# A change to a kernel

A Trainium2 kernel in Tile for eight cores. Each change is traced through the code before it is run; then its result is given, and at the end why.

## The inputs

From the reference program:

~~~python
D_MODEL = 2048
BATCH = 1
SEQ = 256
DEPTH = 1
MLA_HEADS = 8
MLA_Q_RANK = 512
MLA_KV_RANK = 256
MLA_NOPE_DIM = 128
MLA_ROPE_DIM = 64
MLA_V_DIM = 128
MLA_QK_DIM = MLA_NOPE_DIM + MLA_ROPE_DIM
MLA_Q_BLOCK = 128
MOBA_HEADS = 8
MOBA_HEAD_DIM = 128
MOBA_BLOCK = 256
MOBA_TOPK = 3
MOBA_Q_CHUNK = 32
MLA_WIDTH = MLA_HEADS * MLA_V_DIM
MOBA_WIDTH = MOBA_HEADS * MOBA_HEAD_DIM
MIX_WIDTH = MLA_WIDTH + MOBA_WIDTH
IN_SPLITS = (MLA_Q_RANK, MLA_KV_RANK, MLA_ROPE_DIM, MOBA_WIDTH, MOBA_WIDTH, MOBA_WIDTH)
IN_PROJ_DIM = sum(IN_SPLITS)
FFN_DIM = 5632
ROPE_THETA = 10000.0
NORM_EPS = 1e-6
NEG_INF = -1e30
kernel_name = "hymba_mla_moba_macaron_block"
_drawn_inputs = setup_float32
def setup_float32(seed: int = 0) -> dict:
    key = jax.random.key(0)
    ks = jax.random.split(key, 24)
    def w(k, fan_in, fan_out):
        return jax.random.normal(k, (DEPTH, fan_in, fan_out), jnp.float32) * fan_in ** -0.5
    def g(k, n):
        return 1.0 + 0.02 * jax.random.normal(k, (DEPTH, n), jnp.float32)
    return {
        "x": jax.random.normal(ks[0], (BATCH, SEQ, D_MODEL), jnp.float32),
        "ffn1_pre_g": g(ks[1], D_MODEL),
        "ffn1_w_gate": w(ks[2], D_MODEL, FFN_DIM),
        "ffn1_w_up": w(ks[3], D_MODEL, FFN_DIM),
        "ffn1_w_down": w(ks[4], FFN_DIM, D_MODEL),
        "ffn1_post_g": g(ks[5], D_MODEL),
        "mix_pre_g": g(ks[6], D_MODEL),
        "w_in": w(ks[7], D_MODEL, IN_PROJ_DIM),
        "mla_q_norm_g": g(ks[8], MLA_Q_RANK),
        "mla_kv_norm_g": g(ks[9], MLA_KV_RANK),
        "mla_w_uq": w(ks[10], MLA_Q_RANK, MLA_HEADS * MLA_QK_DIM),
        "mla_w_ukv": w(ks[11], MLA_KV_RANK, MLA_HEADS * (MLA_NOPE_DIM + MLA_V_DIM)),
        "mla_out_g": g(ks[12], MLA_WIDTH),
        "moba_out_g": g(ks[13], MOBA_WIDTH),
        "w_out": w(ks[14], MIX_WIDTH, D_MODEL),
        "mix_post_g": g(ks[15], D_MODEL),
        "ffn2_pre_g": g(ks[16], D_MODEL),
        "ffn2_w_gate": w(ks[17], D_MODEL, FFN_DIM),
        "ffn2_w_up": w(ks[18], D_MODEL, FFN_DIM),
        "ffn2_w_down": w(ks[19], FFN_DIM, D_MODEL),
        "ffn2_post_g": g(ks[20], D_MODEL),
    }
def setup_float32(seed=0):
    import zlib
    import numpy as np
    out = dict(_drawn_inputs(seed))
    spreads = {}
    factors = {'ffn1_pre_g': 3.056,
     'ffn1_post_g': 4.423,
     'mla_q_norm_g': 6.387,
     'mla_kv_norm_g': 4.056,
     'mla_out_g': 22.667,
     'moba_out_g': 21.73,
     'mix_post_g': 10.629,
     'ffn2_pre_g': 19.875,
     'ffn2_post_g': 35.069}
    for name, (base, spread) in spreads.items():
        noise = np.random.default_rng([zlib.crc32(name.encode()), seed]).standard_normal(out[name].shape)
        drawn = base * np.exp(spread * noise) if base else spread * noise
        out[name] = __import__('jax').numpy.asarray(drawn.astype(out[name].dtype))
    for name, factor in factors.items():
        out[name] = (out[name] * factor).astype(out[name].dtype)
    return out
def setup_inputs():
    return {k: jnp.asarray(v).astype(jnp.bfloat16) for k, v in setup_float32(0).items()}
~~~

## The kernel

This version passes the check below. Parts that the changes do not touch are left out, as marked.

~~~python
import contextlib
import heapq
import math
import numpy as np
import ml_dtypes
from concourse import mybir
import concourse.bass as bass
BF = mybir.dt.bfloat16
F16 = mybir.dt.float16
F32 = mybir.dt.float32
I32 = mybir.dt.int32
AF = mybir.ActivationFunctionType
# ... lines 13 to 15 left out
EPS = 1e-6
# ... lines 17 to 32 left out
def _consts():
    ident = np.eye(128, dtype=np.float32)
# ... lines 35 to 45 left out
    cb = np.concatenate([ident, rot, kst, mask, dup], axis=1).astype(ml_dtypes.bfloat16)
# ... lines 47 to 55 left out
    c2, s2 = tables(64)
    cf = np.concatenate([c1, s1, blk, m16, np.concatenate([c2, s2], axis=0)], axis=1)
    return cb, cf.astype(np.float32)
class _Sched:
# ... lines 60 to 65 stand in the diff
    def signal(self, key, t):
# ... lines 67 to 77 stand in the diff
                    break
                if k == "S":
                    self.signal(v, t)
                    continue
                if k == "E":
                    if v in self.ev:
                        if self.ev[v] <= t:
                            continue
                        t = self.ev[v]
# ... lines 87 to 92 stand in the diff
                    t += v
                else:
                    s = max(t, self.free[k])
                    self.free[k] = s + v
# ... lines 97 to 103 stand in the diff
    cb_d = nc.inline_tensor(cb_np, "c_bf")
    cf_d = nc.inline_tensor(cf_np, "c_f32")
    pid = nc.sync.partition_id()
    E = mybir.EngineType
    with contextlib.ExitStack() as st:
        st.enter_context(tc.manual_schedule(engines={E.PE, E.Activation, E.DVE, E.Pool, E.SP}))
        wp = st.enter_context(tc.sbuf_pool(name="w", bufs=1))
        ap = st.enter_context(tc.sbuf_pool(name="a", bufs=2))
        pp = st.enter_context(tc.psum_pool(name="ps", bufs=5))
        def big(h, name):
            return pp.tile([128, 512], F32, name=f"{name}_{h}", tag="big", bufs=4)
        def T(h, shape, dt, name, tag, bufs):
            return ap.tile(shape, dt, name=f"{name}_{h}", tag=f"{tag}_{h}", bufs=bufs)
        def misc(h, shape, dt, name):
            return pp.tile(shape, dt, name=f"{name}_{h}", tag=f"misc_{h}", bufs=2)
        chain = []
        def load(out, in_, ahead=6):
            i = nc.sync.dma_start(out=out, in_=in_)
            if len(chain) >= ahead:
                tc.add_manual_dep(
                    i.ins, chain[-ahead].ins.name,
                    mybir.DependencyInfo(mybir.DependencyClass.Sync, mybir.DependencyReason.DATA),
                    reason="dma throttle")
            chain.append(i)
            return i
# ... lines 129 to 131 left out
        YR = [wp.tile([128, 256], F16, name=f"YR_{h}") for h in range(2)]
        b16 = lambda t: t[:, 0:1024].bitcast(BF)
        h16 = lambda t: t[:, 0:1024].bitcast(F16)
# ... lines 135 to 137 left out
        HT = [S1[h][:].bitcast(F16).rearrange("p (r f) -> p r f", r=8) for h in range(2)]
        U1 = [h16(S2[h]).rearrange("p (r f) -> p r f", r=8) for h in range(2)]
        U2f = [S2[h][:].rearrange("p (r f) -> p r f", r=8) for h in range(2)]
        U2 = [S2[h][:].bitcast(F16).rearrange("p (t k) -> p t k", k=18) for h in range(2)]
        OG = [b16(S2[h]).rearrange("p (r f) -> p r f", r=8) for h in range(2)]
        cb = wp.tile([128, 640], BF, name="cb")
# ... lines 144 to 153 stand in the diff
                gs.append(wp.tile([128, 704], BF, name=f"g{n}_{k}", tag="wgu", bufs=37))
                us.append(wp.tile([128, 704], BF, name=f"u{n}_{k}", tag="wgu", bufs=37))
            for k in range(12):
                ds.append(dz[k // 6] if k % 6 == 5 else wp.tile([128, 1024], BF, name=f"d{n}_{k}", tag="wd", bufs=16))
            return gs, us, ds
        dz = [wp.tile([128, 1024], BF, name=f"dz{i}") for i in range(2)]
        for t in dz:
            nc.gpsimd.memset(t[64:128, :], 0.0)
        W1 = ffn_weights(1)
        W2 = ffn_weights(2)
        def load_gu(n, W, k, ahead=6):
# ... lines 165 to 167 left out
        def load_d(n, W, i, ahead=6):
# ... lines 169 to 192 left out
        for nm in ("ffn1_post_g", "mix_pre_g"):
# ... lines 194 to 211 left out
        for nm in ("mix_post_g", "ffn2_pre_g"):
# ... lines 213 to 217 left out
        for i in range(4):
            load(w_o[:, i * 4:(i + 1) * 4, :], ins["w_out"][0, i * 512:(i + 1) * 512, :].rearrange("(k p) f -> p k f", p=128), LATE)
# ... lines 220 to 224 left out
        S = _Sched()
        nc.scalar.preload_act_table_set("natural_log_exp_and_others")
        P = lambda d, l=0.2: ("P", d, l)
        V = lambda d, l=0.13: ("V", d, l)
        A = lambda d, l=0.13: ("A", d, l)
        X = lambda d: ("X", d)
# ... lines 231 to 238 stand in the diff
        dve.memset(ones[:], 1.0)
        ones_q = wp.tile([128, 1], BF, name="ones_q")
        dve.memset(ones_q[:], 1.0 / 512)
        ones_kv = wp.tile([128, 1], BF, name="ones_kv")
# ... lines 243 to 248 left out
        hb3 = [wp.tile([128, 256], BF, name=f"hb3_{h}") for h in range(2)]
        for h in range(2):
            dve.memset(hb3[h][:], 0.0)
        gT = wp.tile([128, 24], F32, name="gT")
        w_uqs = wp.tile([128, 4, 256], F16, name="w_uqs")
        w_ukvs = wp.tile([128, 2, 256], F16, name="w_ukvs")
        gh = {nm: wp.tile([128, 256], F32, name="gh_" + nm) for nm in ("ffn1_post_g", "ffn2_post_g", "G2")}
        kT_n = wp.tile([128, 256], F16, name="kT_n")
        kT_p = wp.tile([128, 256], F16, name="kT_p")
        v_a = wp.tile([128, 2, 128], F16, name="v_a")
        kT_m = wp.tile([128, 256], F16, name="kT_m")
        v_m = wp.tile([128, 2, 128], F16, name="v_m")
        X1 = [wp.tile([128, 256], F32, name=f"x1_{h}") for h in range(2)]
        X2 = [wp.tile([128, 256], F32, name=f"x2_{h}") for h in range(2)]
        X1G = [wp.tile([128, 256], F32, name=f"x1g_{h}") for h in range(2)]
# ... lines 264 to 269 stand in the diff
            lg = T(h, [128, 2], F32, "lg", "lg", 3)
            nc.scalar.activation(lg[:, 0:n], src, AF.Ln, bias=cvals[bias][:], scale=scale)
            yield A(0.17, 0.04)
            nc.scalar.activation(out, lg[:, 0:n], AF.Exp, scale=-0.5)
            for o, c, pw, f in outs:
                nc.scalar.activation(o, lg[:, c:c + 1], AF.Exp, scale=pw, bias=cvals[f][:] if f else 0.0)
            yield A(0.12 * (1 + len(outs)), 0.1)
        cc_box = []
        def send(h, key, out, in_, lat, **kw):
# ... lines 279 to 281 left out
            cc.wait_inc(sem, inc, acquire=[out])
            S.signal(("sent", key), S.now)
            return X(lat)
        def gu_mm(ps, lhs, W, c, k):
# ... lines 286 to 308 stand in the diff
                nc.scalar.activation(th, th, AF.Ln, bias=cvals["one"][:])
# ... lines 310 to 319 stand in the diff
            yield P(0.14)
            dve.tensor_copy(hTt[h][:, 2 * c:2 * c + 2, :], tp[:].rearrange("p (k t) -> p k t", t=128))
            yield V(0.33)
            yield ("S", ("hT", n, h, c))
        def dn_evac(h, n, j, ps):
            if j % 2 == 0:
                nc.scalar.copy(part[h][:, j * 512:(j + 1) * 512], ps[:])
                yield A(0.48)
# ... lines 328 to 353 stand in the diff
            yield ("E", ("hT", n, h, 2))
# ... lines 355 to 378 stand in the diff
            nc.scalar.activation(jk[:, 1664:2048], x[:, 1664:2048], AF.Square, accum_out=ss[:, 2:3])
            S.free["A"] = max(S.free["A"], S.now) + 1.45
# ... lines 381 to 437 stand in the diff
            dve.tensor_scalar(gh["ffn1_post_g"][:], gvec["ffn1_post_g"][:], 0.5, None, ALU.mult)
            yield V(0.2)
            for h in range(2):
                j = T(h, [128, 256], F32, "junk", "junk", 1)
                ss = T(h, [128, 1], F32, "ss", "ss", 2)
                nc.scalar.activation(j[:], xr[h][:], AF.Square, accum_out=ss[:])
                yield A(0.4)
                ps = misc(h, [128, 1], F32, "ssp")
                mm(ps[:], lhsT=blk, rhs=ss[:], start=True, stop=True)
                yield P(0.1)
                yield from rsqrt(h, SC[h][:, 0:1], ps[:], bias="one", outs=[(SC[h][:, 1:2], 0, -1.0, "e256")])
            yield ("E", ("sent", "U10"))
            gps = misc(1, [128, 8], BF, "gps2")
            nc.tensor.transpose(gps[:], grow2[:], ident[0:8, 0:8])
            yield P(0.1)
            dve.tensor_copy(gT[:, 16:24], gps[:])
            yield V(0.1)
            for i in range(4):
                dve.tensor_scalar(w_uqs[:, i, 0:192], w_uq[:, i, :], gT[:, 16 + i:17 + i], None, ALU.mult)
                yield V(0.18, 0.0)
            dve.tensor_scalar(w_uqs[:, :, 192:224], w_uqs[:, :, 160:192], -1.0, None, ALU.mult)
            dve.tensor_copy(w_uqs[:, :, 224:256], w_uqs[:, :, 128:160])
            yield V(0.2, 0.0)
            for i in range(2):
                dve.tensor_scalar(w_ukvs[:, i, :], w_ukv[:, i, :], gT[:, 20 + i:21 + i], None, ALU.mult)
                yield V(0.2, 0.0)
            yield ("T", 65.0)
            dve.tensor_scalar(gh["ffn2_post_g"][:], gvec["ffn2_post_g"][:], 0.5, None, ALU.mult)
            yield V(0.2)
            dve.tensor_tensor(gh["G2"][:], gvec["mix_post_g"][:], gvec["ffn2_pre_g"][:], ALU.mult)
            yield V(0.3)
        def stats(h, src):
            j = T(h, [128, 256], F32, "junk", "junk", 1)
            ss = T(h, [128, 1], F32, "ss", "ss", 2)
# ... lines 472 to 488 left out
        def shard_to_cols(h, u, us):
            tp = misc(h, [128, 256], F16, "utp")
# ... lines 491 to 495 left out
        def middle(h):
            rs = yield from reduce_parts(h, 1)
            hg = T(h, [128, 256], F32, "hg", "hg", 2)
            g = stats(h, rs[:])
            yield next(g)
            dve.tensor_tensor(hg[:], rs[:], gh["ffn1_post_g"][:], ALU.mult)
            r = yield from g
            x1 = X1[h]
            dve.scalar_tensor_tensor(x1[:], hg[:], r[:], xr[h][:], ALU.mult, ALU.add)
            yield V(0.4)
            g = stats(h, x1[:])
            yield next(g)
            xg = T(h, [128, 256], F32, "hg", "hg", 2)
            dve.tensor_tensor(xg[:], x1[:], gvec["mix_pre_g"][:], ALU.mult)
            r = yield from g
            u = T(h, [128, 256], F16, "u", "u", 1)
            dve.tensor_scalar(u[:], xg[:], r[:], None, ALU.mult)
            yield V(0.25)
            us = T(h, [128, 256], F16, "us", "us", 1)
            yield from shard_to_cols(h, u[:], us[:].rearrange("p (a k) -> p a k", k=16))
            yield send(h, f"U1{h}", U1[h], us[:], 3.4, repeat="R p f -> S p R f")
            S.spawn(moba(h), S.now + 1.2, 0.3 * h)
            dve.scalar_tensor_tensor(X1G[h][:], x1[:], SC[h][:, 0:1], gvec["ffn2_pre_g"][:], ALU.mult, ALU.mult)
            yield from mla(h)
            yield from project(h)
            yield from second_norm(h)
# ... lines 522 to 525 left out
        def softmax_pv(h, ps, scale, v, col, gcol, tg):
            nk = 128 * (h + 1)
            snd = send32[h][:].bitcast(F16)
            mx = T(h, [128, 1], F32, "mx", "mx" + tg, 1)
            dve.reduce_max(mx[:], ps[:, 0:nk], axis=mybir.AxisListType.X)
            yield V(0.2 + 0.13 * h)
            nm = T(h, [128, 1], F32, "nm", "nm" + tg, 1)
            dve.tensor_scalar(nm[:], mx[:], scale, -1.0, ALU.mult, ALU.mult)
            yield V(0.07)
            p = T(h, [128, 256], F16, "p", "p" + tg, 1)
# ... lines 536 to 541 stand in the diff
            dgi = T(h, [128, 128], F16, "dgi", "dgi" + tg, 1)
            dve.tensor_scalar(dgi[:], ident16[:], ri[:], None, ALU.mult)
            yield V(0.15)
            tp = misc(h, [128, 256], F32, "ptp")
            for b in range(h + 1):
                mm(tp[:, b * 128:(b + 1) * 128], lhsT=p[:, b * 128:(b + 1) * 128], rhs=dgi[:], start=True, stop=True)
            yield P(0.07 * (h + 1))
            pT = T(h, [128, 256], F16, "pT", "pT" + tg, 1)
            dve.tensor_copy(pT[:, 0:nk], tp[:, 0:nk])
            yield V(0.2 + 0.13 * h)
            o = misc(h, [128, 128], F32, "o")
            for b in range(h + 1):
                mm(o[:], lhsT=v[:, b, :], rhs=pT[:, b * 128:(b + 1) * 128], start=(b == 0), stop=(b == h))
            yield P(0.07 * (h + 1))
            sq = T(h, [128, 128], BF, "sq", "sq" + tg, 1)
            nc.scalar.activation(sq[:], o[:], AF.Square)
            dve.tensor_scalar(snd[:, col * 128:(col + 1) * 128], o[:], gT[:, gcol:gcol + 1], None, ALU.mult)
            yield V(0.2)
            s2 = misc(h, [128, 1], F32, "s2")
            mm(s2[:], lhsT=sq[:], rhs=ones[:], start=True, stop=True)
            yield P(0.07)
            dve.tensor_copy(send32[h][:, 128 + col:129 + col], s2[:])
            yield V(0.07)
            yield ("S", ("head", h, col))
        def moba(h):
# ... lines 567 to 572 stand in the diff
                    mm(qk[:, i * 128:(i + 1) * 128], lhsT=w[:, k, :], rhs=u(k), start=(k == 0), stop=(k == 15))
                    if k % 4 == 3:
                        yield P(0.34, 0.0)
            yield X(0.15)
            qb = T(h, [128, 256], F16, "qb", "qb", 1)
            nc.scalar.copy(qb[:], qk[:, 0:256])
            yield A(0.27)
            mm(qk[:, 256:512], lhsT=rot, rhs=qb[:], start=True, stop=True)
            yield P(0.13)
            t1 = T(h, [128, 2, 128], F16, "t1", "t1", 1)
            t2 = T(h, [128, 2, 128], F16, "t2", "t2", 1)
# ... lines 584 to 589 stand in the diff
            vp = misc(h, [128, 128], F32, "vp")
            for k in range(16):
                mm(vp[:], lhsT=u(k), rhs=w_v[:, k, :], start=(k == 0), stop=(k == 15))
                if k % 4 == 3:
                    yield P(0.34, 0.0)
# ... lines 595 to 600 stand in the diff
                    mm(sm[:, 0:128], lhsT=t[:, 0, :], rhs=kT_m[:, 0:128], start=(i == 0), stop=(i == 1))
            for i, t in enumerate((t1, t2)):
                mm(sm[:, ts], lhsT=t[:, 0, :], rhs=kT_m[:, ts], start=(i == 0), stop=False)
            mm(sm[:, ts], lhsT=ident, rhs=mask, start=False, stop=True)
            yield P(0.25 + 0.14 * h)
            yield from softmax_pv(h, sm, 128 ** -0.5, v_m, 1, 23, "m")
        def mla(h):
            ts = slice(h * 128, (h + 1) * 128)
            u = u1(h)
            lp = misc(h, [128, 128], F32, "lp")
            for k in range(16):
                mm(lp[:], lhsT=w_lat[:, k, :], rhs=u(k), start=(k == 0), stop=(k == 15))
            yield P(1.4)
            yield ("S", ("lat", h))
            ls = T(h, [128, 128], F16, "ls", "ls", 1)
            nc.scalar.copy(ls[:], lp[:])
            yield A(0.2)
            C = CT[h]
            yield send(h, f"CT{h}", C[:], ls[:], 3.1, repeat="R p f -> S p R f")
# ... lines 620 to 625 stand in the diff
                mm(kp, lhsT=C[:, 4 + i, :], rhs=w_ukvs[:, i, :], start=(i == 0), stop=(i == 1))
            yield P(0.26)
            st_ = misc(h, [128, 2], F32, "st")
            for i in range(2):
                mm(st_[:, 0:1], lhsT=sq[:, 4 + i, :], rhs=ones_kv[:], start=(i == 0), stop=(i == 1))
# ... lines 631 to 636 stand in the diff
            mm(pe[:, 128:256], lhsT=kst, rhs=C[:, 6, :], start=True, stop=True)
            for i in range(4):
                mm(qp, lhsT=w_uqs[:, i, 0:128], rhs=C[:, i, :], start=(i == 0), stop=(i == 3))
            for i in range(4):
                mm(st_[:, 1:2], lhsT=sq[:, i, :], rhs=ones_q[:], start=(i == 0), stop=(i == 3))
            rb = T(h, [128, 2], F32, "rb", "rb", 1)
            sc = T(h, [128, 1], F32, "sc", "scq", 1)
            yield from rsqrt(h, rb[:], st_[:], outs=[(sc[:], 1, -0.5, "s192")])
            dgk = T(h, [128, 128], F16, "dgk", "dgk", 1)
            dve.tensor_scalar(dgk[:], ident16[:], rb[:, 0:1], None, ALU.mult)
            yield V(0.15)
            mm(pe[:, 256:384], lhsT=kr[:], rhs=dgk[:], start=True, stop=True)
            tq = T(h, [128, 2, 128], F16, "tq", "tq", 1)
            dve.tensor_tensor(tq[:], pe[:, 0:256].rearrange("p (i t) -> p i t", i=2), cmT[:, ts].unsqueeze(1).to_broadcast([128, 2, 128]), ALU.mult)
            qn = T(h, [128, 128], F16, "qn", "qn", 1)
            nc.scalar.copy(qn[:], qp)
            yield V(0.35)
            mm(pe[:, 384:512], lhsT=dup, rhs=tq[:, 1, :], start=True, stop=True)
            nc.scalar.copy(kT_n[:, ts], pe[:, 256:384])
            yield P(0.07)
# ... lines 657 to 662 stand in the diff
                mm(sa[:, 0:128], lhsT=tq[:, 0, :], rhs=kT_p[:, 0:128], start=False, stop=True)
            mm(sa[:, ts], lhsT=ident, rhs=mask, start=True, stop=False)
            mm(sa[:, ts], lhsT=qn[:], rhs=kT_n[:, ts], start=False, stop=False)
            mm(sa[:, ts], lhsT=tq[:, 0, :], rhs=kT_p[:, ts], start=False, stop=True)
            yield P(0.25 + 0.14 * h)
            yield from softmax_pv(h, sa, sc[:], v_a, 0, 22, "a")
        def project(h):
# ... lines 670 to 675 stand in the diff
            for r in range(8):
                mm(yp[:, 256:512], lhsT=HT[h][:, r, 128:256], rhs=w_o[:, 8 + r, :], start=(r == 0), stop=(r == 7))
            yield P(0.2, 0.05)
            yield from rsqrt(h, rr[:], rr[:], 1.0 / 1024)
            yield P(1.1, 0.0)
            for r in range(8):
                mm(yp[:, 0:256], lhsT=HT[h][:, r, 0:128], rhs=w_o[:, r, :], start=(r == 0), stop=(r == 7))
            yield P(0.7, 0.0)
            yt = T(h, [128, 256], F32, "yt", "hg", 2)
            nc.scalar.activation(yt[:], yp[:, 256:512], AF.Copy, scale=rr[:, 1:2])
            yield P(0.6)
# ... lines 687 to 692 stand in the diff
            yg = T(h, [128, 256], F32, "yg", "hg", 2)
            ygs = T(h, [128, 256], F32, "ygs", "hg", 2)
            g = stats(h, yr[:])
            yield next(g)
            dve.scalar_tensor_tensor(ygs[:], yr[:], SC[h][:, 0:1], gh["G2"][:], ALU.mult, ALU.mult)
            nc.gpsimd.tensor_tensor(yg[:], yr[:], gvec["mix_post_g"][:], ALU.mult)
            r = yield from g
            u = T(h, [128, 256], F16, "u", "u", 1)
            dve.scalar_tensor_tensor(u[:], ygs[:], r[:], X1G[h][:], ALU.mult, ALU.add)
            yield V(0.4, 0.0)
            dve.scalar_tensor_tensor(X2[h][:], yg[:], r[:], X1[h][:], ALU.mult, ALU.add)
            us = us2[h]
            j = T(h, [128, 256], F32, "junk", "junk", 1)
            ss = T(h, [128, 1], F32, "ss", "ss", 2)
# ... lines 707 to 710 left out
            yield send(h, f"U2{h}", U2f[h], us[:], 3.4, repeat="R p f -> S p R f")
            yield ("S", ("U2", h))
            M = T(h, [128, 8, 16], F32, "M", "M", 1)
            dve.tensor_tensor(M[:], U2f[h][:, :, 8].unsqueeze(2).to_broadcast([128, 8, 16]), m16.unsqueeze(1).to_broadcast([128, 8, 16]), ALU.mult)
            yield V(0.3)
            yield X(0.4)
            ps = misc(h, [128, 1], F32, "r2p")
            mm(ps[:], lhsT=M[:].rearrange("p r a -> p (r a)"), rhs=ones_d[:], start=True, stop=True)
            yield P(0.1)
            lg = T(h, [128, 2], F32, "lg", "lg", 3)
            nc.scalar.activation(lg[:, 0:1], ps[:], AF.Ln)
            yield A(0.15, 0.04)
# ... lines 723 to 729 stand in the diff
            yield ("E", ("U2", 0))
            for c in range(3):
                yield from gu(0, 2, c, u2(0), W2, R2[0])
            yield from dn(0, 2, W2)
            yield ("E", ("U2", 1))
            for c in range(3):
                yield from gu(1, 2, c, u2(1), W2, R2[1])
            yield from dn(1, 2, W2)
        def final(h):
            rs = yield from reduce_parts(h, 2)
            hg = T(h, [128, 256], F32, "hg", "hg", 2)
            g = stats(h, rs[:])
            yield next(g)
            dve.tensor_tensor(hg[:], rs[:], gh["ffn2_post_g"][:], ALU.mult)
            r = yield from g
            o = T(h, [128, 256], BF, "xo", "us", 1)
            dve.scalar_tensor_tensor(o[:], hg[:], r[:], X2[h][:], ALU.mult, ALU.add)
            yield V(0.4)
            yield send(h, f"OG{h}", OG[h], o[:], 2.5, repeat="R p f -> S p R f")
            nc.sync.dma_start(
                out=outs[0][0, h * 128:(h + 1) * 128, :].rearrange("(r a) (q f) -> (a q) r f", a=16, f=256),
                in_=OG[h])
        KEYS = [k + str(h) for h in range(2) for k in ("rv1", "U1", "CT", "HT", "YR", "U2", "rv2", "OG")]
        def opener():
            yield ("E", ("prep", 0))
            yield ("E", ("prep", 1))
            nc.scalar.preload_act_table_set("exp_and_others")
            cc = st.enter_context(tc.collective(
                replica_groups=GROUP, sems=len(KEYS),
# ... lines 759 to 765 stand in the diff
~~~

## The check

Each version is built for the chip and then run in the instruction-level simulator with its race detector on. The run must end, and the outputs must be finite and agree with the reference within bounds. A version can fail by a data race, a semaphore race, a deadlock, NaN or inf, wrong values, a read of memory that it has not written, or a refusal by the build. The simulator fills memory that was never written with NaN and refuses most reads of bytes that still belong to an earlier tile. Tile gives a tile its slot at its first write; tiles of one tag take their slots in the order in which the code first writes them, while other ready work may be reordered; a deadlock over slots is found when the kernel is built.

## Change 1, to the kernel above

~~~diff
--- before.py
+++ after.py
@@ -60,6 +60,7 @@
     def __init__(self):
         self.free = {"P": 0.0, "V": 0.0, "A": 0.0}
         self.ev, self.blocked, self.heap, self.n = {}, {}, [], 0
+        self.slots, self.queue, self.now = 4, [], 0.0
     def spawn(self, gen, t, bias=0.0):
         heapq.heappush(self.heap, (t + bias, self.n, t, bias, gen))
         self.n += 1
@@ -67,11 +68,17 @@
         self.ev[key] = t
         for g, t0, bias in self.blocked.pop(key, []):
             self.spawn(g, max(t, t0), bias)
+    def release(self):
+        self.slots += 1
+        while self.queue and self.queue[0][3] <= self.slots:
+            g, t, bias, n = self.queue.pop(0)
+            self.slots -= n
+            self.spawn(g, max(t, self.now), bias)
     def run(self):
         while self.heap:
             _, _, t, bias, g = heapq.heappop(self.heap)
-            self.now = t
             while True:
+                self.now = t
                 try:
                     k, v, *w = g.send(None)
                 except StopIteration:
@@ -87,6 +94,12 @@
                     else:
                         self.blocked.setdefault(v, []).append((g, t, bias))
                         break
+                elif k == "B":
+                    if self.queue or self.slots < v:
+                        self.queue.append((g, t, bias, v))
+                        break
+                    self.slots -= v
+                    continue
                 elif k == "T":
                     t = max(t, v)
                 elif k == "X":
@@ -97,7 +110,7 @@
                     t = s + v + (w[0] if w else 0.13)
                 self.spawn(g, t, bias)
                 break
-        assert not self.blocked, list(self.blocked)
+        assert not self.blocked and not self.queue, (list(self.blocked), self.queue)
 def kernel(tc, ins, outs):
     nc = tc.nc
     cb_np, cf_np = _consts()
@@ -144,10 +157,10 @@
         ident, rot, kst, mask, dup = (cb[:, i * 128:(i + 1) * 128] for i in range(5))
         grow = wp.tile([16, 128], BF, name="grow")
         grow2 = wp.tile([8, 128], BF, name="grow2")
+        load(cb[:, 0:128], cb_d[:, 0:128])
+        load(grow[0:16, :], ins["ffn1_pre_g"][0, :].rearrange("(k p) -> k p", p=128))
         load(xin[0][:, 0:1024], ins["x"][0, 0:128, 0:1024])
-        nc.scalar.dma_start(out=cb[:, 0:128], in_=cb_d[:, 0:128])
         load(xin[0][:, 1024:2048], ins["x"][0, 0:128, 1024:2048])
-        nc.scalar.dma_start(out=grow[0:16, :], in_=ins["ffn1_pre_g"][0, :].rearrange("(k p) -> k p", p=128))
         def ffn_weights(n):
             gs, us, ds = [], [], []
             for k in range(16):
@@ -231,8 +244,10 @@
         mm = nc.tensor.matmul
         dve = nc.vector
         ident16 = wp.tile([128, 128], F16, name="ident16")
+        zero = wp.tile([128, 256], BF, name="zero")
+        dve.memset(zero[:], 0.0)
         cvals = {}
-        for nm, val in (("eps", EPS), ("one", 1.0), ("c40", 40.0), ("s192", -0.5 * math.log(192.0)), ("e256", math.log(256 * EPS))):
+        for nm, val in (("eps", EPS), ("one", 1.0), ("half", math.log(0.5)), ("c40", 40.0), ("s192", -0.5 * math.log(192.0)), ("e256", math.log(256 * EPS))):
             cvals[nm] = wp.tile([128, 1], F32, name="cv_" + nm)
             dve.memset(cvals[nm][:], val)
         ones = wp.tile([128, 1], BF, name="ones")
@@ -264,6 +279,7 @@
         SC = [wp.tile([128, 2], F32, name=f"sc_{h}") for h in range(2)]
         part = [wp.tile([128, 2048], BF, name=f"part_{h}") for h in range(2)]
         hTt = [wp.tile([128, 6, 128], BF, name=f"hT_{h}") for h in range(2)]
+        R1 = [wp.tile([128, 4], F32, name=f"r1_{h}") for h in range(2)]
         R2 = [wp.tile([128, 2], F32, name=f"r2_{h}") for h in range(2)]
         def rsqrt(h, out, src, scale=1.0, bias="eps", outs=()):
             n = src.shape[1]
@@ -286,23 +302,24 @@
             c0, cw = CHUNKS[c]
             mm(ps[:, 0:cw], lhsT=lhs, rhs=W[0][k][:, c0:c0 + cw], start=(k == 0), stop=False)
             mm(ps[:, 256:256 + cw], lhsT=lhs, rhs=W[1][k][:, c0:c0 + cw], start=False, stop=(k == 15))
-            return P(2 * cw / (1950 if S.now > 22 else 1250), 0.0)
-        def silu(h, n, c, ps, r=None):
+            return P(2 * cw / (1950 if S.now > 13 else 1250), 0.0)
+        def silu(h, n, c, ps, r):
             c0, cw = CHUNKS[c]
             th = T(h, [128, 256], F32, "th", "th", 3)
-            if r is not None:
-                yield ("E", ("r2", h))
+            yield ("E", ("r", n, h))
             th = th[:, 0:cw]
             hb = hb3[h] if c == 2 else T(h, [128, 256], BF, "hb", "hb", 2)
-            if (n, h) == (1, 0) or (n, h, c) == (1, 1, 0):
-                nc.scalar.activation(th, ps[:, 0:cw], AF.Tanh, scale=0.5)
+            if n == 1 and (h, c) != (1, 2):
+                nc.scalar.activation(th, ps[:, 0:cw], AF.Tanh, scale=r[:, 2:3])
                 yield A(0.27, 0.1)
                 dve.scalar_tensor_tensor(th, th, 1.0, ps[:, 0:cw], ALU.add, ALU.mult)
                 yield V(0.4, 0.06)
-                dve.scalar_tensor_tensor(hb[:, 0:cw], th, 0.5, ps[:, 256:256 + cw], ALU.mult, ALU.mult)
+                dve.scalar_tensor_tensor(hb[:, 0:cw], th, r[:, 3:4], ps[:, 256:256 + cw], ALU.mult, ALU.mult)
                 yield V(0.4)
+                if (h, c) != (1, 1):
+                    S.release()
             else:
-                nc.scalar.activation(th, ps[:, 0:cw], AF.Relu, bias=cvals["c40"][:], scale=1.0 if r is None else r[:, 0:1])
+                nc.scalar.activation(th, ps[:, 0:cw], AF.Relu, bias=cvals["c40"][:], scale=r[:, 0:1])
                 yield A(0.42, 0.02)
                 nc.scalar.activation(th, th, AF.Exp, bias=cvals["c40"][:], scale=-1.0)
                 yield A(0.4, 0.02)
@@ -310,10 +327,11 @@
                 yield A(0.4, 0.02)
                 nc.scalar.activation(th, th, AF.Exp, scale=-1.0)
                 yield A(0.4, 0.06)
-                dve.scalar_tensor_tensor(th, th, 1.0 if r is None else r[:, 1:2], ps[:, 0:cw], ALU.mult, ALU.mult)
+                dve.scalar_tensor_tensor(th, th, r[:, 1:2], ps[:, 0:cw], ALU.mult, ALU.mult)
                 yield V(0.4, 0.06)
                 dve.tensor_tensor(hb[:, 0:cw], th, ps[:, 256:256 + cw], ALU.mult)
                 yield V(0.36)
+                S.release()
             tp = misc(h, [128, 256], BF, "tp")
             nc.tensor.transpose(tp[:, 0:128], hb[:, 0:128], ident)
             nc.tensor.transpose(tp[:, 128:256], hb[:, 128:256], ident)
@@ -328,26 +346,27 @@
             else:
                 dve.tensor_copy(part[h][:, j * 512:(j + 1) * 512], ps[:])
                 yield V(0.6)
+            S.release()
             yield ("S", ("dn", n, h, j))
-        def gu(h, n, c, lhs, W, r=None, arr=None):
+        def gu(h, n, c, lhs, W, r):
+            yield ("B", 1)
             ps = big(h, "gu")
             for k in range(16):
-                if arr:
-                    yield ("T", arr(k))
                 yield gu_mm(ps, lhs(k), W, c, k)
             S.spawn(silu(h, n, c, ps, r), S.now + 0.3)
-        def dn(h, n, W, arr=None):
+        def dn_mm(h, W, ps, j, k):
+            mm(ps[:], lhsT=hTt[h][:, k, :], rhs=W[2][j // 2 * 6 + k][:, j % 2 * 512:(j % 2 + 1) * 512], start=(k == 0), stop=(k == 5))
+            return P(0.263, 0.0)
+        def dn(h, n, W):
             ps = {}
             def part_mm(j, k):
-                if arr:
-                    yield ("T", arr(j // 2 * 6 + k))
-                mm(ps[j][:], lhsT=hTt[h][:, k, :], rhs=W[2][j // 2 * 6 + k][:, j % 2 * 512:(j % 2 + 1) * 512], start=(k == 0), stop=(k == 5))
-                yield P(0.263, 0.0)
+                yield dn_mm(h, W, ps[j], j, k)
                 if k == 5:
-                    S.spawn(dn_evac(h, n, j, ps[j]), S.now + 0.45)
+                    S.spawn(dn_evac(h, n, j, ps[j]), S.now + 0.2)
             for c in range(2):
                 yield ("E", ("hT", n, h, c))
             for j in range(3):
+                yield ("B", 1)
                 ps[j] = big(h, "dn")
                 for k in range(4):
                     yield from part_mm(j, k)
@@ -355,24 +374,42 @@
             for j in range(3):
                 for k in range(4, 6):
                     yield from part_mm(j, k)
+            yield ("B", 1)
             ps[3] = big(h, "dn")
             for k in range(6):
                 yield from part_mm(3, k)
-        xT = [part[h][:].bitcast(F16).rearrange("p (k t) -> p k t", k=16) for h in range(2)]
+        xT = [part[h][:].rearrange("p (k t) -> p k t", k=16) for h in range(2)]
         def consts():
-            yield ("T", 12.4)
-            dve.tensor_copy(ident16[:], ident)
-            yield V(0.2)
-            yield ("T", 13.2)
+            warm = misc(0, [128, 256], F32, "warm")
+            for _ in range(11):
+                mm(warm[:], lhsT=zero[:, 0:128], rhs=zero[:], start=True, stop=True)
+            yield ("T", 10.9)
             gps = misc(0, [128, 16], BF, "gps")
             nc.tensor.transpose(gps[:], grow[:], ident[0:16, 0:16])
             yield P(0.1)
             dve.tensor_copy(gT[:, 0:16], gps[:])
             yield V(0.1)
             yield ("S", "gT")
+            dve.tensor_copy(ident16[:], ident)
+            yield V(0.1)
         def prep(h, t0):
-            yield ("T", t0)
             x, jk = xin[h], b16(S2[h])
+            yield ("E", "gT")
+            for i in range(4):
+                yield ("T", t0 + (0.85 if h == 0 and i > 1 else 0.0))
+                tp = misc(h, [128, 4, 128], F32, "xtp")
+                for k in range(4):
+                    kk = i * 4 + k
+                    mm(tp[:, k, :], lhsT=x[:, kk * 128:(kk + 1) * 128], rhs=ident, start=True, stop=True)
+                yield P(0.3)
+                nd = 3 - i % 2
+                k0 = i * 4
+                dve.tensor_tensor(xT[h][:, k0:k0 + nd, :], tp[:, 0:nd, :], gT[:, k0:k0 + nd].unsqueeze(2).to_broadcast([128, nd, 128]), ALU.mult)
+                for k in range(nd, 4):
+                    nc.scalar.activation(xT[h][:, k0 + k, :], tp[:, k, :], AF.Copy, scale=gT[:, k0 + k:k0 + k + 1])
+                S.free["V"] = max(S.free["V"], S.now) + 0.15 * nd + 0.05
+                yield A(0.252 * (4 - nd))
+                yield ("S", ("x", h, i))
             ss = T(h, [128, 4], F32, "ss1", "ss1", 1)
             nc.scalar.activation(jk[:, 0:1024], x[:, 0:1024], AF.Square, accum_out=ss[:, 0:1])
             dve.scalar_tensor_tensor(jk[:, 1024:1664], x[:, 1024:1664], 1.0, x[:, 1024:1664], ALU.mult, ALU.mult, accum_out=ss[:, 1:2])
@@ -381,57 +418,64 @@
             yield V(0.75, 0.75)
             dve.tensor_scalar(ss[:, 3:4], ss[:, 0:1], ss[:, 1:2], ss[:, 2:3], ALU.add, ALU.add)
             yield V(0.2)
-            rr = T(h, [128, 1], F32, "ms", "ms", 2)
-            yield from rsqrt(h, rr[:], ss[:, 3:4], 1.0 / 2048)
-            yield ("E", "gT")
-            dg = T(h, [128, 128], F16, "dg", "dg", 1)
-            dve.tensor_scalar(dg[:], ident16[:], rr[:], None, ALU.mult)
-            yield V(0.15)
-            for i in range(4):
-                tp = misc(h, [128, 4, 128], F32, "xtp")
-                for k in range(4):
-                    kk = i * 4 + k
-                    mm(tp[:, k, :], lhsT=x[:, kk * 128:(kk + 1) * 128], rhs=dg[:], start=True, stop=True)
-                yield P(0.43 if h == 0 else 0.3)
-                nd = 2 if i % 2 == 0 else 1
-                k0 = i * 4
-                dve.tensor_tensor(xT[h][:, k0:k0 + nd, :], tp[:, 0:nd, :], gT[:, k0:k0 + nd].unsqueeze(2).to_broadcast([128, nd, 128]), ALU.mult)
-                for k in range(nd, 4):
-                    nc.scalar.activation(xT[h][:, k0 + k, :], tp[:, k, :], AF.Copy, scale=gT[:, k0 + k:k0 + k + 1])
-                S.free["V"] = max(S.free["V"], S.now) + 0.15 * nd + 0.05
-                yield A(0.252 * (4 - nd))
-                yield ("S", ("x", h, i))
+            R = R1[h]
+            yield from rsqrt(h, R[:, 0:1], ss[:, 3:4], 1.0 / 2048, outs=[
+                (R[:, 1:2], 0, -1.0, None), (R[:, 2:3], 0, -0.5, "half"), (R[:, 3:4], 0, -1.0, "half")])
+            yield ("S", ("r", 1, h))
             yield ("S", ("prep", h))
         def arr_gu1(k):
-            return 14.8 + 1.09 * k + (1.6 if k >= 3 else 0)
+            return 13.5 + 1.09 * k + (1.6 if k >= 3 else 0)
         def arr_dn1(i):
-            return 32.8 + 0.8 * (i + 1)
-        def ffn1():
-            lhs = [lambda k: xT[0][:, k, :], lambda k: xT[1][:, k, :]]
-            ps = [big(0, "gu"), big(0, "gu"), big(0, "gu"), big(1, "gu")]
-            LAG = 8
-            for k in range(16 + LAG):
-                if k < 16:
-                    yield ("E", ("x", 0, k // 4))
-                    yield ("T", arr_gu1(k))
-                    for c in range(3):
-                        yield gu_mm(ps[c], lhs[0](k), W1, c, k)
-                    if k == 15:
-                        for c in range(3):
-                            S.spawn(silu(0, 1, c, ps[c]), S.now + 0.3)
-                if k >= LAG:
-                    yield ("E", ("x", 1, (k - LAG) // 4))
-                    yield gu_mm(ps[3], lhs[1](k - LAG), W1, 0, k - LAG)
-            S.spawn(silu(1, 1, 0, ps[3]), S.now + 0.3)
-            yield from dn(0, 1, W1, arr_dn1)
-            yield from gu(1, 1, 1, lhs[1], W1)
-            yield from gu(1, 1, 2, lhs[1], W1)
+            return 31.4 + 0.8 * (i + 1)
+        def ffn1a():
+            yield ("B", 3)
+            ps = [big(0, "gu") for _ in range(3)]
+            yield ("S", "a")
+            for k in range(16):
+                yield ("E", ("x", 0, k // 4))
+                yield ("T", arr_gu1(k))
+                for c in range(3):
+                    yield gu_mm(ps[c], xT[0][:, k, :], W1, c, k)
+            for c in range(3):
+                S.spawn(silu(0, 1, c, ps[c], R1[0]), S.now + 0.3)
+            for half in range(2):
+                ps = [None, None]
+                for k in range(6):
+                    if k % 2 == 0:
+                        yield ("E", ("hT", 1, 0, k // 2))
+                    yield ("T", arr_dn1(half * 6 + k))
+                    if k == 0:
+                        yield ("B", 2)
+                    for j in range(2):
+                        if k == 0:
+                            ps[j] = big(0, "dn")
+                        yield dn_mm(0, W1, ps[j], half * 2 + j, k)
+                for j in range(2):
+                    S.spawn(dn_evac(0, 1, half * 2 + j, ps[j]), S.now + 0.2)
+        def ffn1b():
+            yield ("E", "a")
+            yield ("B", 1)
+            ps = [big(1, "gu"), misc(1, [128, 512], F32, "gu")]
+            for k in range(16):
+                yield ("E", ("x", 1, k // 4))
+                yield ("T", arr_gu1(k))
+                for c in range(2):
+                    yield gu_mm(ps[c], xT[1][:, k, :], W1, c, k)
+            for c in range(2):
+                S.spawn(silu(1, 1, c, ps[c], R1[1]), S.now + 0.3)
+            yield ("B", 1)
+            ps = big(1, "gu")
+            for k in range(16):
+                yield gu_mm(ps, xT[1][:, k, :], W1, 2, k)
+            S.spawn(silu(1, 1, 2, ps, R1[1]), S.now + 0.3)
             yield from dn(1, 1, W1)
             for i in (5, 11):
                 load_d(2, W2, i, LATE)
         def late_consts():
             yield ("E", "open")
             yield ("E", ("hT", 1, 1, 0))
+            yield ("E", ("hT", 1, 1, 1))
+            yield ("E", ("hT", 1, 0, 2))
             nc.scalar.preload_act_table_set("natural_log_exp_and_others")
             yield A(1.3)
             yield ("T", 45.2)
@@ -536,6 +580,7 @@
             rs = T(h, [128, 1], F32, "rs", "rs" + tg, 1)
             nc.scalar.activation(p[:, 0:nk], ps[:, 0:nk], AF.Exp, bias=nm[:], scale=scale, accum_out=rs[:])
             yield A(0.3 + 0.13 * h)
+            S.release()
             ri = T(h, [128, 1], F32, "ri", "ri" + tg, 1)
             dve.reciprocal(ri[:], rs[:])
             yield V(0.07)
@@ -567,6 +612,7 @@
             ts = slice(h * 128, (h + 1) * 128)
             u = u1(h)
             yield ("E", ("lat", h))
+            yield ("B", 1)
             qk = big(h, "qk")
             for i, w in enumerate((w_q, w_k)):
                 for k in range(16):
@@ -584,6 +630,7 @@
             nc.gpsimd.tensor_tensor(t1[:], qb[:].rearrange("p (i t) -> p i t", i=2), cosT[:, ts].unsqueeze(1).to_broadcast([128, 2, 128]), ALU.mult)
             dve.tensor_tensor(t2[:], qk[:, 256:512].rearrange("p (i t) -> p i t", i=2), sinT[:, ts].unsqueeze(1).to_broadcast([128, 2, 128]), ALU.mult)
             yield V(0.35)
+            S.release()
             yield X(0.4)
             dve.tensor_tensor(kT_m[:, ts], t1[:, 1, :], t2[:, 1, :], ALU.add)
             yield V(0.15)
@@ -595,6 +642,7 @@
             yield X(0.15)
             nc.scalar.copy(v_m[:, h, :], vp[:])
             yield A(0.2)
+            yield ("B", 1)
             sm = big(h, "sm")
             if h:
                 for i, t in enumerate((t1, t2)):
@@ -620,6 +668,7 @@
             sq = T(h, [128, 6, 128], BF, "csq", "csq", 1)
             nc.scalar.activation(sq[:, 4:6, :], C[:, 4:6, :], AF.Square)
             nc.scalar.activation(sq[:, 0:4, :], C[:, 0:4, :], AF.Square)
+            yield ("B", 1)
             pr = big(h, "pr")
             kp, qp = pr[:, 0:256], pr[:, 256:384]
             for i in range(2):
@@ -631,6 +680,7 @@
             kr = T(h, [128, 128], F16, "kr", "kr", 1)
             nc.scalar.copy(kr[:], kp[:, 0:128])
             yield P(0.1)
+            yield ("B", 1)
             pe = big(h, "pe")
             for i in range(4):
                 mm(pe[:, 0:128], lhsT=w_uqs[:, i, 128:256], rhs=C[:, i, :], start=(i == 0), stop=(i == 3))
@@ -657,6 +707,9 @@
             nc.scalar.copy(kT_p[:, ts], pe[:, 384:512])
             nc.scalar.activation(v_a[:, h, :], kp[:, 128:256], AF.Copy, scale=rb[:, 0:1])
             yield A(0.2)
+            S.release()
+            S.release()
+            yield ("B", 1)
             sa = big(h, "sa")
             if h:
                 mm(sa[:, 0:128], lhsT=qn[:], rhs=kT_n[:, 0:128], start=True, stop=False)
@@ -670,6 +723,7 @@
             yield ("E", ("head", h, 0))
             yield ("E", ("head", h, 1))
             yield send(h, f"HT{h}", HT32[h], send32[h][:], 3.3, repeat="R p f -> S p R f")
+            yield ("B", 1)
             yp = big(h, "yp")
             rr = T(h, [128, 2], F32, "rr2", "rr2", 1)
             dve.reduce_sum(rr[:], HT32[h][:, :, 128:130].rearrange("p r c -> p c r"), axis=mybir.AxisListType.X)
@@ -687,6 +741,7 @@
             y = T(h, [128, 256], F16, "y", "u", 1)
             dve.scalar_tensor_tensor(y[:], yp[:, 0:256], rr[:, 0:1], yt[:], ALU.mult, ALU.add)
             yield V(0.4)
+            S.release()
             yield send(h, f"YR{h}", YR[h][:], y[:], 2.2, rearrange="R (S a) f -> S (a R) f")
         def second_norm(h):
             yr = YR[h]
@@ -723,7 +778,7 @@
             nc.scalar.activation(R2[h][:, 0:1], lg[:, 0:1], AF.Exp, scale=-0.5)
             nc.scalar.activation(R2[h][:, 1:2], lg[:, 0:1], AF.Exp, scale=-1.0)
             yield A(0.3, 0.05)
-            yield ("S", ("r2", h))
+            yield ("S", ("r", 2, h))
         def u2(h):
             return lambda k: U2[h][:, :, k]
         def ffn2():
@@ -759,7 +814,7 @@
                 shared_outs=[t[:] for t in (*S1, *S2, *CT, *YR)]))
             cc_box[:] = [cc, dict(zip(KEYS, cc.sems))]
             yield ("S", "open")
-        for gen, bias in ((consts(), 0), (prep(0, 11.8), 0), (prep(1, 20.0), 0), (ffn1(), 0.1), (opener(), 0), (late_consts(), 0.3),
-                          (middle(0), 0), (middle(1), 0.3), (ffn2(), 0.1), (final(0), 0.3), (final(1), 0)):
+        for gen, bias in ((consts(), 0), (prep(0, 11.5), 0), (prep(1, 17.1), 0), (ffn1a(), 0.1), (ffn1b(), 0.8), (opener(), 0), (late_consts(), 0.3),
+                          (middle(0), 0), (middle(1), 0.3), (ffn2(), 1.0), (final(0), 0.3), (final(1), 0)):
             S.spawn(gen, 0.0, bias)
         S.run()
~~~

### Trace

**Step 1. The hunks in order.**
- `_Sched`: a counter `slots = 4`, a FIFO `queue`, `release`, the request `"B"`, `now` updated on every resume, and the final assert extended.
- Loads: `cb[:, 0:128]` and `grow` move from the scalar queue to `load`, ahead of `xin[0]`.
- Constants: `zero` [128,256] BF, `cvals["half"]` and `R1` [128,4] F32 per half.
- `silu`: takes `r` always, waits `("r", n, h)`, scales with columns of `r`, and releases.
- `dn_evac`, `gu`, `dn`: slot requests and releases, and `dn_mm` split out.
- `xT`: now BF over `part`, no F16 bitcast.
- `consts`: 11 matmuls into misc_0 `warm`; `ident16` copied after `gT`.
- `prep`: transposes raw `x` by `ident`, then computes the norm into `R1`.
- `ffn1` splits into `ffn1a` and `ffn1b`; one gate/up tile takes a misc_1 slot.
- `late_consts`: more waits.
- `softmax_pv`, `moba`, `mla`, `project`: `("B", 1)` and releases.
- `second_norm`, spawn list: key renamed, times and biases changed.

**Step 2. The scheduler request.** `"B"` with enough slots subtracts and continues the generator; otherwise it queues. `release` adds one, and for each head that fits it subtracts `n` and spawns the generator, which resumes after its `yield`. Nothing is subtracted twice. The queue is strictly FIFO, so a request for 2 can hold back later requests for 1.

**Step 3. Does each release follow the last read of its bank?** Both `silu` branches release after the last op that reads `ps[:, 256:256 + cw]`. `dn_evac` releases after its copy. `qk` is last read by `t2`, before its release. `sa` and `sm` are last read by the Exp. `pr` is last read by `v_a` and `pe` by `kT_p`, and the two releases follow. `yp` is last read by `y`. Each `big` has one request; the exempt `(h, c) == (1, 1)` is the misc tile. The counts balance.

**Step 4. Can holders of slots wait on each other?** `ffn1a` takes 3, then `"a"` lets `ffn1b` take the fourth. Four silus release without requesting. In `dn`, three tiles are held while `("hT", n, h, 2)` is awaited; that silu already owns its bank. The fourth request comes after all three evacuations are spawned. In `mla`, `pr` is held while `pe` is requested; only two such holders exist, leaving two slots whose holders (`qk`, `sm`, `yp`, `gu`, `dn`) finish without a request needed for their release. With both `mla` holding `pr`, a slot still returns. No cycle.

**Step 5. The misc_1 slot.** The tag has two slots. Emission: `xtp` 0, 1 and 2, then `gu` after `("x", 1, 0)`, then `xtp` 3. `gu` lives until its silu, and its trips k = 12 to 15 need `xtp` 3. Could `xtp` 3 need the slot that `gu` holds? Slots come from a free pool, not by rotation: `xtp` 1 goes, `gu` takes the freed slot, then `xtp` 3 takes the slot that `xtp` 2 leaves. Each `xtp` is read only by a DVE multiply and ACT copies needing no further PSUM. `silu(1,1,0)` needs one slot for `tp`, which is the other one. `late_consts` waits on both h = 1 keys before its misc_1 tiles. The [128,512] F32 tile is exactly 2 KiB, one bank.

**Step 6. Accumulation in that bank.** `start=(k == 0)` on columns 0 onward clears the bank's bits; the up half with `start=False` overwrites at k = 0 and adds later. The Trainium skill's PSUM page states this for disjoint columns in one bank, provided `first_mm` is issued first, which `gu_mm` does. `xtp` uses four complete starts on disjoint columns, so nothing still accumulates when bits clear.

**Step 7. The algebra of the late norm.** With L = ln(mean + eps), `R` holds r = exp(-L/2), r², r/2 and r²/2. Tanh branch: `(tanh(r·p/2) + 1)·p`, then times r²/2 and the up value, which is silu(r·p)·(r·up). Other branch: sigmoid of r·p, times r², times p, times up. Both match. `"half"` exists in `cvals`; `None` gives bias 0.0. `("r", 1, h)` is signalled after all four columns are emitted, so no column is read unwritten. `xT` in BF adds a rounding of about 2^-9, of the order of the existing BF `hTt`.

**Step 8. First writers.** `zero` is memset before the matmuls. `gT` columns 0 to 15 are written before `"gT"`. `nd` is 3, 2, 3, 2; DVE writes columns `k0` to `k0+nd-1` and ACT the rest, so all 16 are covered. `ident16` is emitted directly after the signal, long before softmax. `hb3` keeps its zero tail. `part[0]` is overwritten by `dn_evac(0,1,..)` only after `ffn1a` emitted k = 15; `part[1]` only after chunk 2 of `ffn1b`. `warm` is never read, which harms nothing.

**Step 9. The moved load of `dz`.** `load_d(2, W2, i, LATE)` for 5 and 11 overwrites `dz`, and sits at the end of `ffn1b`, while `ffn1a` also reads `dz` at k = 5. Could it be emitted before `ffn1a` reads index 11? `ffn1a` asks for its second pair no earlier than `arr_dn1(6)` = 37.0 and reads index 11 from 41.0. `ffn1b` shares the PE with `ffn1a` and ends its first two chunks no earlier than about 37. Chunk 2 then takes over 3 µs, ending past 40, and its six-stage silu adds about 3, so `("hT", 1, 1, 2)` comes past 43. Six matmuls, a slot request and six more follow: past 46. Moreover `dn(1)` needs three slots while `ffn1a` holds two of four, so its j = 2 normally waits for `ffn1a`'s evacuation. The order rests on modelled time, with a margin; the load is then emitted after the reads and Tile orders it.

**Step 10. Tables, other queues, space.** `opener` preloads after both norms' Ln; `late_consts` reloads the log set after the tanh silus it names, (1,0), (1,1) and (0,2). The remaining tanh chunks start no later than (0,2) from the same loop. The placement of loads by the compiler also guards this. `load` on SP carries plain copies. `zero` and `R1` are offset by the removed `dg` and `ms` tiles.

**Step 11. Cross-half reads.** `sa` of h = 1 reads `kT_n[:, 0:128]`. Half 1 starts behind half 0, and FIFO keeps its `pe` and `sa` requests behind half 0's `pe`. `sm` likewise trails `kT_m` of half 0 through `("lat", 1)` and the bias.

**Step 12. Weighing.** No certain fault was met. The riskiest new access is the write of `dz` by `load_d(2, W2, i, LATE)` against `ffn1a`'s reads, closed by `yield ("E", ("hT", n, h, 2))` and the slot requests in `dn`. Next is the long-lived misc_1 tile, closed by free-pool allocation. The forecast is a pass; a failure would most likely be a slot deadlock or wrong values.

Verdict before the run: it passes the check (chance of passing: 77 in 100).

### Result

The version passed the check.

## Why change 1 passed

A near version deadlocked:

~~~text
concourse.bass_interp.DeadlockException: Deadlock detected!
Tile pr_0_943 (needed by I-944, InstMatmult from kernel.py::645) is waiting for a slot of tag 'big' of pool 'ps' (bufs=4); all of that tag's slots are held by dn_1_847, dn_1_867, dn_1_878, qk_0_902.
If the tiles on a line above must be live at the same time, raise bufs= for their tag or give some of them another tag.
Core 0, ins I-945, InstMatmult from kernel.py::645 deadlocked waiting for instruction I-944, InstMatmult from kernel.py::645 to start in instruction I-945
Core 0, ins I-948, InstMatmult from kernel.py::599 deadlocked waiting for instruction I-945, InstMatmult from kernel.py::645 to start in instruction I-948
[cut]
~~~

From that version to this one (the hunks that bear on the fault; 14 others are left out):

~~~diff
--- before.py
+++ after.py
@@ -61,4 +61,5 @@
         self.free = {"P": 0.0, "V": 0.0, "A": 0.0}
         self.ev, self.blocked, self.heap, self.n = {}, {}, [], 0
+        self.slots, self.queue, self.now = 4, [], 0.0
     def spawn(self, gen, t, bias=0.0):
         heapq.heappush(self.heap, (t + bias, self.n, t, bias, gen))
@@ -68,9 +69,15 @@
         for g, t0, bias in self.blocked.pop(key, []):
             self.spawn(g, max(t, t0), bias)
+    def release(self):
+        self.slots += 1
+        while self.queue and self.queue[0][3] <= self.slots:
+            g, t, bias, n = self.queue.pop(0)
+            self.slots -= n
+            self.spawn(g, max(t, self.now), bias)
     def run(self):
         while self.heap:
             _, _, t, bias, g = heapq.heappop(self.heap)
-            self.now = t
             while True:
+                self.now = t
                 try:
                     k, v, *w = g.send(None)
@@ -88,4 +95,10 @@
                         self.blocked.setdefault(v, []).append((g, t, bias))
                         break
+                elif k == "B":
+                    if self.queue or self.slots < v:
+                        self.queue.append((g, t, bias, v))
+                        break
+                    self.slots -= v
+                    continue
                 elif k == "T":
                     t = max(t, v)
@@ -331,6 +347,8 @@
                 dve.tensor_copy(part[h][:, j * 512:(j + 1) * 512], ps[:])
                 yield V(0.6)
+            S.release()
             yield ("S", ("dn", n, h, j))
         def gu(h, n, c, lhs, W, r):
+            yield ("B", 1)
             ps = big(h, "gu")
             for k in range(16):
@@ -349,4 +367,5 @@
                 yield ("E", ("hT", n, h, c))
             for j in range(3):
+                yield ("B", 1)
                 ps[j] = big(h, "dn")
                 for k in range(4):
@@ -587,4 +613,5 @@
             u = u1(h)
             yield ("E", ("lat", h))
+            yield ("B", 1)
             qk = big(h, "qk")
             for i, w in enumerate((w_q, w_k)):
@@ -604,4 +631,5 @@
             dve.tensor_tensor(t2[:], qk[:, 256:512].rearrange("p (i t) -> p i t", i=2), sinT[:, ts].unsqueeze(1).to_broadcast([128, 2, 128]), ALU.mult)
             yield V(0.35)
+            S.release()
             yield X(0.4)
             dve.tensor_tensor(kT_m[:, ts], t1[:, 1, :], t2[:, 1, :], ALU.add)
@@ -640,4 +669,5 @@
             nc.scalar.activation(sq[:, 4:6, :], C[:, 4:6, :], AF.Square)
             nc.scalar.activation(sq[:, 0:4, :], C[:, 0:4, :], AF.Square)
+            yield ("B", 1)
             pr = big(h, "pr")
             kp, qp = pr[:, 0:256], pr[:, 256:384]
~~~

The easy place to break is the tag `big`: four slots, shared by generators whose emission order the scheduler sets, on a PE that issues in that order. The near version deadlocked there and shows it. `pr_0_943` was emitted while `dn_1_847`, `dn_1_867`, `dn_1_878` and `qk_0_902` held all four slots. The message has I-948, at kernel line 599, waiting for I-945 to start. The hunk headers put `qk = big(h, "qk")` at line 589 of that version, so line 599 is the `rot` matmul into `qk`, whose result `t2` must read before `qk` is free. So the matmul that frees a slot stood behind the matmul that needed one. The three `dn` tiles likely lacked their k = 4 and 5 matmuls, also emitted later.

The passing code puts `yield ("B", 1)` before `pr = big(h, "pr")`. With `slots` at 0, the generator goes to `queue` and emits nothing. `S.release()` follows the evacuation copy in `dn_evac`, and in `moba` it follows `t2`. When `pr` is emitted, the last use of some earlier bank is therefore already in the program ahead of it. The rule comes from the code and the message: with the PE issuing in emission order, a matmul that first writes a tile while all slots of its tag are held may be emitted only once the matmuls that an earlier holder's last reader waits for have been emitted.

On a chip. No chip run of this version is shown, and a pass in the simulator leaves that open.

The trace in hindsight. The forecast was right. Steps 3 and 4 decided it: one request per `big`, each release after the last read, no cycle among holders. Neither stated that PE order turns a late-emitted freeing matmul into the deadlock.

Step 4 is false in "holders (`qk`, `sm`, `yp`, `gu`, `dn`) finish without a request needed for their release": `dn` holds j = 0 and 1 while requesting j = 2, and their k = 4, 5 matmuls come only afterwards. Two `dn` tiles plus two `pr` tiles would fill all four slots; whether that state is reachable rests on `reduce_parts`, left out.

Step 9 used chunk widths from the left-out `CHUNKS`; step 11's FIFO argument was partly a guess about timing. The pass settles the slot, `dz` and cross-half doubts for the order in which this program emits its instructions.

To carry over. When generators emit work for one in-order engine through a pool of few slots, check that each tile's first write is emitted only after that engine's work that the last reader of the slot it will take waits for (and after that reader itself, if it runs on that engine), and look for holders that request another slot before they can release.
